# A change to a kernel

A Trainium2 kernel in Tile. Each change is traced through the code before it is run; then its result is given, and at the end why.

## The inputs

From the reference program:

~~~python
D_MODEL = 1024
BATCH = 1
SEQ = 1024
DEPTH = 2
CHUNK = 64
N_EVEN = (DEPTH + 1) // 2
N_ODD = DEPTH // 2
NORM_EPS = 1e-6
RW_WIDTH = D_MODEL // 2
RW_HEAD = 64
RW_HEADS = RW_WIDTH // RW_HEAD
RW_DECAY_LORA = 64
RW_AAA_LORA = 64
RW_GATE_LORA = 128
RW_COLS = 3 * RW_WIDTH + RW_DECAY_LORA + RW_AAA_LORA + RW_GATE_LORA
RW_LN_EPS = 64e-5
MB_WIDTH = D_MODEL // 2
MB_HEAD = 64
MB_HEADS = MB_WIDTH // MB_HEAD
MB_GROUPS = 2
MB_STATE = 128
MB_CONV = 4
MB_CONV_CH = MB_WIDTH + 2 * MB_GROUPS * MB_STATE
MB_COLS = MB_WIDTH + MB_CONV_CH + MB_HEADS
MB_NORM_EPS = 1e-5
EVEN_COLS = RW_COLS + MB_COLS
EVEN_OUT = RW_WIDTH + MB_WIDTH
ML_HEADS = 8
ML_V_WIDTH = D_MODEL
ML_QK_WIDTH = D_MODEL // 2
ML_DV = ML_V_WIDTH // ML_HEADS
ML_DQK = ML_QK_WIDTH // ML_HEADS
ML_GATE_CAP = 15.0
ODD_COLS = 2 * ML_QK_WIDTH + 2 * ML_V_WIDTH + 2 * ML_HEADS
N_MEM = 256
XA_HEADS = 4
XA_HEAD = D_MODEL // XA_HEADS
D_FF = 4 * D_MODEL
kernel_name = 'hybrid_rwkv7_mamba2_mlstm_trunk'
~~~

The reference program's inputs, by name, type and shape:

~~~text
x: float32 [1, 1024, 1024]
mem: float32 [1, 256, 1024]
norm_mix_pre: float32 [2, 1024]
norm_mix_post: float32 [2, 1024]
norm_xa_pre: float32 [2, 1024]
norm_xa_post: float32 [2, 1024]
norm_mem: float32 [2, 1024]
norm_ff_pre: float32 [2, 1024]
norm_ff_post: float32 [2, 1024]
xa_wq: float32 [2, 1024, 1024]
xa_wk: float32 [2, 1024, 1024]
xa_wv: float32 [2, 1024, 1024]
xa_wo: float32 [2, 1024, 1024]
ff_up: float32 [2, 1024, 4096]
ff_down: float32 [2, 4096, 1024]
ev_w_in: float32 [1, 1024, 3336]
ev_w_out: float32 [1, 1024, 1024]
rw_mu: float32 [1, 1792]
rw_w0: float32 [1, 512]
rw_w2: float32 [1, 64, 512]
rw_a0: float32 [1, 512]
rw_a2: float32 [1, 64, 512]
rw_g2: float32 [1, 128, 512]
rw_k_k: float32 [1, 512]
rw_k_a: float32 [1, 512]
rw_r_k: float32 [1, 8, 64]
rw_ln_w: float32 [1, 512]
rw_ln_b: float32 [1, 512]
mb_conv_w: float32 [1, 4, 1024]
mb_conv_b: float32 [1, 1024]
mb_dt_bias: float32 [1, 8]
mb_A_log: float32 [1, 8]
mb_D: float32 [1, 8]
mb_norm_w: float32 [1, 512]
ml_w_in: float32 [1, 1024, 3088]
ml_w_out: float32 [1, 1024, 1024]
ml_b_gates: float32 [1, 16]
ml_norm_w: float32 [1, 1024]
~~~

## The kernel

This version passes the check below. Parts that the changes do not touch are left out, as marked.

~~~python
import math
from contextlib import ExitStack
import numpy as np
import concourse.bass as bass
import concourse.tile as tile
from concourse import mybir
from concourse._compat import with_exitstack
F32 = mybir.dt.float32
BF16 = mybir.dt.bfloat16
F32R = mybir.dt.float32r
AF = mybir.ActivationFunctionType
ALU = mybir.AluOpType
P = 128
T = 1024
D = 1024
NT = T // P
NK = D // P
CH = 64
NCH = T // CH
NORM_EPS = 1e-6
RW_LN_EPS = 64e-5
MB_EPS = 1e-5
GATE_CAP = 15.0
CDEC = math.exp(-0.5)
C_ID, C_ONE, C_MU, C_CAU, C_LEV = 0, 128, 256, 384, 512
C_N = 576
Q_MU, Q_W0, Q_A0, Q_KK, Q_KA, Q_RK, Q_LW, Q_LB, Q_CW, Q_CB, Q_MBN, Q_MLN, Q_S = 0, 14, 18, 22, 26, 30, 34, 38, 42, 74, 82, 86, 94
Q_N = 97
def const_table():
    c = np.zeros((P, C_N), np.float32)
    p = np.arange(P)
    s = p % CH
    t = np.arange(CH)
    c[:, C_ID:C_ID + P] = np.eye(P)
    c[:, C_ONE:C_ONE + P] = (p[:, None] // CH) == (p[None, :] // CH)
    c[:, C_MU:C_MU + CH] = s[:, None] < t[None, :]
    c[:, C_MU + CH:C_MU + 2 * CH] = s[:, None] <= t[None, :]
    c[:, C_LEV:C_LEV + CH] = ((s[:, None] // 32) % 2 == 1) & ((t[None, :] // 32) % 2 == 0)
    c[:, C_CAU:C_CAU + P] = p[:, None] <= p[None, :]
    return c
def row_bcast(ap, n, parts=P):
    return bass.AP(ap.tensor, ap.offset, [[0, parts], [1, n]])
class Trunk:
    def __init__(self, ctx, tc, A):
# ... lines 45 to 56 left out
        self.wr = self.pool(ctx, "wr", 2)
        self.pm = ctx.enter_context(tc.tile_pool(name="pm", bufs=2, space=bass.MemoryType.PSUM))
# ... lines 59 to 61 left out
        self.dram = ctx.enter_context(tc.tile_pool(name="scratch", bufs=1, space=bass.MemoryType.DRAM))
        on = self.ed.tile([P, D], F32, name=self.n("on"), tag="xn")
        nc.vector.memset(on[0:1, 0:P], 1.0)
        g = self.ed.tile([P, D], F32, name=self.n("gain"), tag="gain")
        nc.gpsimd.dma_start(g[0:1, :], A["norm_mem"][0:1, :])
        self.m0 = [self.ed.tile([P, D], F32, name=self.n("x"), tag="xo") for _ in range(2)]
# ... lines 68 to 73 left out
        self.ct = self.cp.tile([P, C_N], F32, name="ct")
        nc.gpsimd.dma_start(self.ct[:, C_ID:C_ID + P], A["consts"][:, C_ID:C_ID + P])
        nc.sync.dma_start(self.ct[:, C_ID + P:], A["consts"][:, C_ID + P:])
        self.pc = self.cp.tile([P, Q_N], F32, name="pc")
        nc.sync.dma_start(self.pc[:], A["pcols"])
        self.nh = self.cp.tile([P, 8], F32, name="nh")
# ... lines 80 to 82 left out
    def n(self, s):
        self.uid += 1
        return f"{s}_{self.uid}"
    def pool(self, ctx, name, bufs=1, side=None):
        return ctx.enter_context(self.tc.tile_pool(name=self.n(name), bufs=bufs, reuse_waits="tile", side=side))
    def scratch(self, shape, dt=F32):
        nm = self.n("scr")
        return self.dram.tile(shape, dt, name=nm, tag=nm)
    def xtp(self, pool):
        return [pool.tile([P, NK, T], F32R, name=self.n(s), tag=s) for s in ("xth", "xtl")]
    def w8(self, pool):
        t = [pool.tile([P, 2, 1024], F32R, name=self.n("w8"), tag=f"w{k}") for k in range(NK)]
        return [(x[:, 0, :], x[:, 1, :]) for x in t]
    def psd(self):
        return self.pd.tile([P, 1024], F32, name=self.n("pd"), tag="pd")
    def narrow(self, on):
        self.px.close()
        pool = lambda n, b: self.px.enter_context(self.tc.tile_pool(name=self.n(n), bufs=b, space=bass.MemoryType.PSUM))
        self.pd = self.ph = self.pq = None
        if on:
            self.ph, self.pq = pool("ph", 3), pool("pq", 1)
        else:
            self.pd = pool("pd", 2)
    def psu(self):
        return self.psd() if self.ph is None else self.ph.tile([P, 512], F32, name=self.n("ph"), tag="ph")
    def psm(self, chain=False, pre=False):
        if chain and self.pq is not None:
            return self.pq.tile([P, 512], F32, name=self.n("pq"), tag="pq")
        self.ps_n += 1
        tag = "pk" if (chain or pre if self.ps_apart else self.ps_n % 2) else "pm"
        return self.pm.tile([P, 512], F32, name=self.n("pm"), tag=tag)
    def bg(self, gen, lat=0.0, first=False, ahead=0):
        s = [self.pt + lat, gen, self.pt, ahead]
        if first:
            self.streams.insert(0, s)
        else:
            self.streams.append(s)
    def _ready(self, s):
        r = s[0]() if callable(s[0]) else s[0]
        return None if r is None else max(r, s[2])
    def _step(self, s):
        self.cur = s
        try:
            if s[3]:
                with self.tc.high_priority(s[3]):
                    y = next(s[1])
            else:
                y = next(s[1])
            s[0] = y if callable(y) else self.pt + y * self.lag
            s[2] = self.pt
        except StopIteration:
            self.streams.remove(s)
    def tick(self):
        again = True
        while again:
            again = False
            for s in self.streams:
                r = self._ready(s)
                if r is not None and r <= self.pt:
                    self._step(s)
                    again = True
                    break
    def until(self, cond):
        while not cond():
            best = None
            for s in self.streams:
                r = self._ready(s)
                if r is not None and (best is None or r < best[0]):
                    best = (r, s)
            assert best is not None, "streams wait for each other"
            self.pt = max(self.pt, best[0])
            self._step(best[1])
    def drain(self):
        self.until(lambda: not self.streams)
    def mm(self, out, lhsT, rhs, start=True, stop=True):
        n = 1
        for _, c in rhs.ap[1:]:
            n *= c
        if lhsT.dtype == F32R:
            self.pt += max(0.1225, n / 2400 + 0.003)
        else:
            self.pt += max(0.1, 4 * n / 2400 + 0.02)
        self.nc.tensor.matmul(out, lhsT=lhsT, rhs=rhs, start=start, stop=stop)
    def tr(self, out, in_, ident=None):
        self.pt += 0.1225
        self.nc.tensor.transpose(out, in_, self.ident if ident is None else ident)
    def mm3(self, out, a, b, start, stop):
        self.mm(out, a[0], b[0], start, False)
        self.mm(out, a[0], b[1], False, False)
        self.mm(out, a[1], b[0], False, stop)
        self.tick()
    def split(self, hi, lo, src):
        self.nc.scalar.activation(hi, src, AF.Copy)
        self.nc.vector.tensor_tensor(lo, src, hi.bitcast(F32), ALU.subtract)
    def weights(self, src, scale=None, zero=None, into=None, raw=None):
        nc = self.nc
        self.raw_n += 1
        pool = self.wx if self.wx is not None and self.raw_n % 3 == 0 else self.wr
        if raw is None:
            raw = pool.tile([P, 1024], F32, name=self.n("wr"), tag="wr")
# ... lines 183 to 187 left out
        if into is None:
            w = self.wb.pop(0) if isinstance(self.wb, list) else self.wb
            w = w.tile([P, 2, 1024], F32R, name=self.n("wb"), tag="wb")
# ... lines 191 to 199 left out
    def wstream(self, specs, ahead=1):
        got = []
        def load(i):
            while len(got) <= min(i, len(specs) - 1):
                s = specs[len(got)]
                got.append(self.weights(**s) if isinstance(s, dict) else self.weights(s))
        def get(i):
            load(i + ahead)
            w, got[i] = got[i], None
            return w
        get.load = load
        return get
    def fm_half(self, ps, w, xt, h):
        sl = slice(512 * h, 512 * h + 512)
        for k in range(NK):
            c = slice(128 * k, 128 * k + 128)
            self.mm3(ps[:, sl], (w[0][:, c], w[1][:, c]), (xt[0][:, k, sl], xt[1][:, k, sl]), k == 0, k == NK - 1)
    def fm(self, w, xt):
        ps = self.psd()
        for h in range(2):
            self.fm_half(ps, w, xt, h)
        return ps
    def fm_two(self, ws, xt, cond):
        pss = [self.psd() for _ in ws]
        for h in range(2):
            if h:
                self.until(cond)
            for ps, w in zip(pss, ws):
                self.fm_half(ps, w, xt, h)
        return pss
    def rstd(self, ss, n, eps, cols=1):
        nc = self.nc
        r1 = self.sm.tile([P, cols], F32, name=self.n("r1"), tag=f"r1{cols}")
        nc.gpsimd.tensor_scalar(r1[:], ss, 1.0 / n, eps, ALU.mult, ALU.add)
        r2 = self.sm.tile([P, cols], F32, name=self.n("r2"), tag=f"r2{cols}")
        nc.gpsimd.tensor_tensor(r2[:], r1[:], self.nh[:, :cols], ALU.pow)
        return r2
    def rms(self, src, junk, n=1024):
        ss = self.sm.tile([P, 1], F32, name=self.n("ss"), tag="ss")
        self.nc.scalar.activation(junk, src, AF.Square, accum_out=ss[:])
        return self.rstd(ss[:], n, NORM_EPS)
    def gain(self, row):
        g = self.ed.tile([P, D], F32, name=self.n("gain"), tag="gain", bufs=2)
        self.nc.sync.dma_start(g[:], row_bcast(row, D))
        return g
    def transpose_split(self, x, hi, lo):
        for h in range(2):
            ps = self.psm()
            for j in range(4):
                self.tr(ps[:, 128 * j:128 * j + 128], x[:, 512 * h + 128 * j:512 * h + 128 * j + 128])
            v = ps[:].rearrange("p (k t) -> p k t", t=128)
            self.split(hi[:, 4 * h:4 * h + 4, :], lo[:, 4 * h:4 * h + 4, :], v)
    def prenorm(self, x, gain, xn=None):
        if xn is None:
            xn = self.ed.tile([P, D], F32, name=self.n("xn"), tag="xn")[:]
        r = self.rms(x[:], xn)
        self.nc.vector.scalar_tensor_tensor(xn, x[:], r[:], gain[:], ALU.mult, ALU.mult)
        return xn
    def postnorm(self, ps, xsrc, xdst, gain, y=None, xo=None, last=False):
        nc = self.nc
        if xo is None:
            xo = self.ed.tile([P, D], F32, name=self.n("xo"), tag="xo")
            nc.sync.dma_start(xo[:], xsrc)
        if y is None:
            y = self.ed.tile([P, D], F32, name=self.n("y"), tag="xn")[:]
        H = [slice(0, 512), slice(512, 1024)]
        if not isinstance(ps, list):
            ps = [ps[:, h] for h in H]
        ss = self.sm.tile([P, 2], F32, name=self.n("ssh"), tag="ssh")
        for i, (p, h) in enumerate(zip(ps, H)):
            j = self.ed.tile([P, 512], BF16, name=self.n("j"), tag="xj", bufs=1)
            nc.scalar.activation(j[:], p, AF.Square, scale=1.0 / 32, accum_out=ss[:, i:i + 1])
            nc.vector.tensor_tensor(y[:, h], p, gain[:, h], ALU.mult)
        r1 = self.sm.tile([P, 1], F32, name=self.n("r1"), tag="r11")
        nc.gpsimd.tensor_scalar(r1[:], ss[:, 0:1], ss[:, 1:2], NORM_EPS, ALU.add, ALU.add)
        r = self.sm.tile([P, 1], F32, name=self.n("r2"), tag="r21")
# ... lines 276 to 284 left out
    def load_norm(self, src, gain, tiles, cond, free, done, x=None):
        yield cond
        if x is None:
            x = self.ed.tile([P, D], F32, name=self.n("x"), tag="xo")
            self.nc.sync.dma_start(x[:], src)
        xn = self.prenorm(x, gain)
        yield 6.5
        yield lambda: 0.0 if free() else None
        hi, lo = tiles()
        self.transpose_split(xn, hi, lo)
        done[0] += 1
    def tail_norm(self, xo, gain, hi, lo, done, lat=5.0, xn=None):
        xn = self.prenorm(xo, gain, xn)
        yield lat
        self.transpose_split(xn, hi, lo)
        done[0] += 1
    def memside(self, l, KP, VP, p1, p2, wx, ahead):
        nc, A = self.nc, self.A
        self.wx = wx
        mh, ml = [p1.tile([P, NK, 256], F32R, name=self.n(s), tag=s) for s in ("mh", "ml")]
        g, x = (self.g0, self.m0) if l == 0 else (self.gain(A["norm_mem"][l]), (None, None))
        done = [0]
        for mt in range(2):
            sl = slice(128 * mt, 128 * mt + 128)
            self.bg(self.load_norm(A["mem"][0, sl, :], g, lambda sl=sl: (mh[:, :, sl], ml[:, :, sl]), lambda: 0.0, lambda: True, done, x[mt]))
        self.tick()
        if l == 0:
            self.until(lambda: done[0] == 2)
        ws = self.wstream([A["xa_wkT"][l, j] for j in range(NK)] + [A["xa_wqT"][l, 128 * j:128 * j + 128, :] for j in range(NK)]
                          + [A["xa_wvT"][l, j] for j in range(NK)] + [A["xa_wo"][l, 128 * j:128 * j + 128, :] for j in range(NK)], ahead)
        self.until(lambda: done[0] == 2)
        U = 512 if self.ph is not None else 1024
        for i in range(2):
            th, tl = [p1.tile([P, NK, 256], F32R, name=self.n(s), tag=s) for s in ("th", "tl")]
# ... lines 319 to 331 left out
            for h in range(4):
                w = [ws(w0 + 2 * h), ws(w0 + 1 + 2 * h)]
                for mt in range(2):
                    c = slice(128 * mt, 128 * mt + 128)
                    o = p2.tile([P, 1024], F32, name=self.n("mo"), tag="mo")
                    for q in range(1024 // U):
                        ps = self.psu()
                        for z in range(U // 512 if i else U // 256):
                            for kt in range(2):
# ... lines 341 to 344 left out
                                else:
                                    x = 512 * mt + U // 2 * q + 128 * z
                                    self.mm3(ps[:, 256 * z:256 * z + 256], (w[kt][0][:, x:x + 128], w[kt][1][:, x:x + 128]), (th[:, j, :], tl[:, j, :]), kt == 0, kt == 1)
                        if mt == 1 and q == 0:
                            ws.load(w0 + 2 * h + 2)
                        nc.scalar.activation(o[:, U * q:U * q + U], ps[:, :U], AF.Copy, scale=1.0 if i else 1.0 / 16)
# ... lines 351 to 356 left out
    def mix_tile(self, ps, col, out, pool):
        nc = self.nc
        sh = pool.tile([P, T], F32, name=self.n("sh"), tag="cv")
        v = (lambda x: x.rearrange("p (c t) -> p c t", t=CH)) if len(out.shape) == 3 else lambda x: x
        nc.gpsimd.memset(sh[:, 0:1], 0.0)
        nc.scalar.activation(out, v(ps[:]), AF.Copy, scale=self.omu[:, col:col + 1])
        nc.scalar.activation(sh[:, 1:], ps[:, :T - 1], AF.Copy, scale=self.pc[:, Q_MU + col:Q_MU + col + 1])
        nc.vector.tensor_tensor(out, out, v(sh[:]), ALU.add)
    def newton(self, x, y, u, eng=None):
        nc = self.nc
        nc.vector.tensor_tensor(u, x, y, ALU.mult)
        nc.vector.tensor_tensor(u, u, y, ALU.mult)
        nc.vector.tensor_scalar(u, u, -0.5, 1.5, ALU.mult, ALU.add)
        nc.vector.tensor_tensor(y, y, u, ALU.mult)
    def rw_pair(self, p, km, rm, va, lora, wa, rm64, pool, pt, S):
# ... lines 372 to 374 left out
        nt = lambda s: self.ed.tile([P, T], F32, name=self.n(s), tag=s)
        H = (slice(0, 512), slice(512, 1024))
# ... lines 377 to 385 left out
        L = nt("xo")
        v3 = lambda x: x.rearrange("p (c t) -> p c t", t=CH)
        nc.vector.tensor_tensor_scan(L[:], rm64[:], sg[:], 0.0, mul, add)
        rkw = self.sm.tile([P, P], F32, name=self.n("rkw"), tag="rkw", bufs=1)
# ... lines 390 to 396 left out
        u = pt.tile([P, T], F32, name=self.n("u"), tag="tmp")
# ... lines 398 to 401 left out
        bk = pool.tile([P, NCH, 3, CH], F32, name=self.n("bk"), tag="bk")
        va.append(pool.tile([P, NCH, 4, CH], F32, name=self.n("va"), tag="va"))
# ... lines 404 to 440 left out
        for g in range(4):
# ... lines 442 to 447 left out
            AB = pt.tile([P, 2, 4, P], F32, name=self.n("AB"), tag="tmp")
# ... lines 449 to 451 left out
            for i in range(2):
                tm = pool.tile([P, 4, P], F32, name=self.n("tm"), tag=f"tm{i}")
# ... lines 454 to 461 left out
    def rw_inverse(self, q, pool, pt, S):
        nc = self.nc
        yield lambda: 0.0 if self.rw_done[0] >= 2 * q + 2 else None
        B = 32
        block = lambda s: self.ed.tile([P, B, B], F32, name=self.n(s), tag="xo") if q else pool.tile([P, B, B], F32, name=self.n(s), tag=s)
# ... lines 467 to 478 left out
        for i in range(1, B):
            if i < 8 and i % 4 == 1 or i >= 8:
                pr = pt.tile([P, B, B], F32, name=self.n("pr"), tag="tmp")
# ... lines 482 to 496 left out
    def rw_chunk(self, c, S, pool, sgd, g2):
# ... lines 498 to 501 left out
        NB = 2
        q4 = lambda v: v.rearrange("p (a t) -> p a t", a=4)
        nt = lambda s, b=None: pool.tile([P, 4, CH], F32, name=self.n(s), tag=s, bufs=b)
# ... lines 505 to 511 left out
        AB = pool.tile([P, 4, 2, P], F32, name=self.n("cAB"), tag="cAB")
        self.ld2(AB[:], S["ABK"][c])
        BK = pool.tile([P, 4, 2, CH], F32, name=self.n("cBK"), tag="cBK")
        self.ld2(BK[:].rearrange("p a j t -> p a (j t)"), S["TM"][0, c])
        UV = pool.tile([P, 4, 2, CH], F32, name=self.n("cUV"), tag="cUV")
# ... lines 517 to 529 left out
        X = nt("cR")
# ... lines 531 to 541 left out
        R = akv
        if S0 is not None:
# ... lines 544 to 547 left out
            R = nt("cR")
# ... lines 549 to 557 left out
        if c < NCH - 1:
# ... lines 559 to 562 left out
            S1 = pool.tile([P, 4, CH], F32, name=self.n("S"), tag="S")
# ... lines 564 to 571 left out
        if x == 0:
            if self.rp_done[0] < w - 1:
                yield lambda: 0.0 if self.rp_done[0] >= w - 1 else None
            self.yw = pool.tile([P, 8, CH], F32, name=self.n("yw"), tag="yw")
# ... lines 576 to 587 left out
    def rw_post(self, w, yw, S, sgd, g2):
# ... lines 589 to 591 left out
        t1 = self.ed.tile([P, 2, 512], F32, name=self.n("pt"), tag="xo")
        sq = self.ed.tile([P, 8, CH], F32, name=self.n("pt"), tag="xn")
# ... lines 594 to 596 left out
        st = self.sm.tile([P, 2, 8], F32, name=self.n("st"), tag="st")
# ... lines 598 to 618 left out
    def yts(self, w):
        if w not in self.yt:
            self.yt[w] = [self.yp.tile([P, NK, P], F32R, name=self.n(s), tag=s) for s in ("yth", "ytl")]
            self.yt_n[w] = 0
        return self.yt[w]
    def yt_part(self, w):
        self.yt_n[w] += 1
        self.yt_t[w] = self.pt + 1.5
    def mb_conv(self, i, ps, pool, S):
        nc, pc = self.nc, self.pc
        e = pool.tile([P, T], F32, name=self.n("ce"), tag="cv")
        col = lambda k: pc[:, Q_CW + 4 * i + k:Q_CW + 4 * i + k + 1]
        nc.scalar.activation(e[:], ps[:], AF.Identity, scale=col(3), bias=pc[:, Q_CB + i:Q_CB + i + 1])
        sg = pool.tile([P, T], F32, name=self.n("cs"), tag="cv")
        nc.scalar.copy(sg[:], ps[:])
        for d in (1, 2, 3):
            nc.vector.scalar_tensor_tensor(e[:, d:], sg[:, :T - d], col(3 - d), e[:, d:], ALU.mult, ALU.add)
        nc.scalar.activation(sg[:], e[:], AF.Sigmoid)
        nc.gpsimd.tensor_tensor(e[:], e[:], sg[:], ALU.mult)
        self.st1(S["XBC"][:, :, i, :].rearrange("w p t -> p w t"), e[:].rearrange("p (w t) -> p w t", t=P))
    def rm128(self, pool):
        r = pool.tile([8, T], F32, name=self.n("rm128"), tag="tmp")
        self.nc.gpsimd.memset(r[:], 1.0)
        self.nc.gpsimd.memset(r[:].rearrange("p (w t) -> p w t", t=P)[:, :, 0:1], 0.0)
        return r
    def mb_dt(self, ps, pool, S):
        nc, pc = self.nc, self.pc
        nt = lambda s: pool.tile([8, T], F32, name=self.n(s), tag="cv")
        A8 = self.sm.tile([8, 1], F32, name=self.n("A8"), tag="A8")
# ... lines 648 to 661 left out
    def mb_z(self, i, ps, pool, S):
        nc = self.nc
        e = pool.tile([P, T], F32, name=self.n("ze"), tag="cv")
        nc.scalar.copy(e[:], ps[:])
        sg = pool.tile([P, T], F32, name=self.n("zs"), tag="cv")
        nc.scalar.activation(sg[:], ps[:], AF.Sigmoid)
        nc.gpsimd.tensor_tensor(e[:], e[:], sg[:], ALU.mult)
        self.st1(S["Z"][:, :, i, :].rearrange("w p t -> p w t"), e[:].rearrange("p (w t) -> p w t", t=P))
    def mb_window(self, w, S, Db, pool):
# ... lines 671 to 675 left out
        nt = lambda s: pool.tile([P, 512], F32, name=self.n(s), tag=s, bufs=1)
        yield lambda: 0.0 if self.mw_s[0] >= w else None
        xbc = pool.tile([P, 8, P], F32, name=self.n("xbc"), tag="xbc", bufs=1)
# ... lines 679 to 681 left out
        aB = pool.tile([P, 8, P], F32, name=self.n("aB"), tag="aB", bufs=1)
        ad = S["AD"][0, :, ws]
        self.ld2(aB[:], bass.AP(ad.tensor, ad.offset, [[0, P], [T, 8], [1, P]]))
        a8 = pool.tile([8, 2, P], F32, name=self.n("a8"), tag="a8", bufs=1)
# ... lines 686 to 690 left out
        aT = self.sm.tile([P, 2, 8], F32, name=self.n("aT"), tag="aT")
# ... lines 692 to 695 left out
        xdt, y = nt("xdt"), pool.tile([P, 512], F32, name=self.n("my"), tag="my")
# ... lines 697 to 703 left out
        Bt = pool.tile([P, 2, P], F32, name=self.n("Bt"), tag="Bt", bufs=1)
        nc.scalar.copy(Bt[:].rearrange("p g n -> p (g n)"), ps[:, :256])
        CB = pool.tile([P, 2, P], F32, name=self.n("CB"), tag="CB", bufs=1)
        cau = ct[:, C_CAU:C_CAU + P]
        nc.vector.tensor_tensor(CB[:], ps[:, 256:].rearrange("p (g t) -> p g t", g=2), cau.unsqueeze(1).broadcast_to([P, 2, P]), mul)
        ea = self.sm.tile([P, 3, 8], F32, name=self.n("ea"), tag="ea")
# ... lines 710 to 713 left out
        G = aB
# ... lines 715 to 724 left out
        if w < NT - 1:
# ... lines 726 to 729 left out
            M1 = pool.tile([P, 512], F32, name=self.n("M"), tag="M")
# ... lines 731 to 754 left out
        ss = self.sm.tile([P, 2], F32, name=self.n("ss2"), tag="ss2")
# ... lines 756 to 770 left out
    def mix_join(self, w, S):
        yield lambda: 0.0 if self.op_done[0] >= w - 1 and self.mw_done[0] >= w and self.rp_done[0] > w and self.mb_done[0] > w else None
        y = self.wr.tile([P, NK, P], F32, name=self.n("yr"), tag="wr")
        nc = self.nc
        self.ld2(y[:].rearrange("p (a k) t -> p a (k t)", a=2), S["Y"][w].rearrange("a p t -> p a t"))
        yield 3.0
        yt = self.yts(w)
        self.split(yt[0][:], yt[1][:], y[:])
        self.yt_part(w)
        self.mw_done[0] += 1
    def outproj(self, ws, wo, x_in, x_out, gain):
        yts = [self.yt.pop(w) for w in ws]
        H = (slice(0, 512), slice(512, 1024))
# ... lines 784 to 791 left out
        for w, hv in zip(ws, halves):
            self.postnorm(hv, x_in[P * w:P * w + P, :], x_out[P * w:P * w + P, :], gain)
            self.op_done[0] += 1
    def mixer0(self, xt, near, sides, prev, x_in, x_out, cond, mem):
        nc, A, pc = self.nc, self.A, self.pc
        S = {"AR0": self.scratch([NCH, P, 4, CH]), "AR1": self.scratch([NCH, P, 4, CH]), "BV": self.scratch([NT, P, 4, P]),
             "ABK": self.scratch([NCH, P, 4, 2, P]), "TM": self.scratch([2, NCH, P, 4, P]), "T": self.scratch([2, NCH, P, 4, CH]),
             "Y": self.scratch([NT, 2, P, 512]), "XBC": self.scratch([NT, P, 8, P]), "Z": self.scratch([NT, P, 4, P]), "AD": self.scratch([2, 8, T])}
        self.S0 = self.M0 = None
        self.km_free, self.v_free, self.v_done, self.mw_s = [0], [0], [0], [0]
        self.S_c, self.S_t, self.inv_t = 0, 0.0, 0.0
        self.rw_done, self.inv_done, self.ck_done, self.mw_done, self.mb_done = [0], [0], [0], [0], [0]
        self.yt, self.yt_n, self.yt_t = {}, {}, {}
        self.rp_done, self.op_done = [0], [0]
        far = ExitStack()
        self.wb = self.pool(near, "wb", 2, sides[0])
        pt = self.pool(near, "tmp", 2, sides[0])
        pq = self.pool(far, "mq", 1, sides[1])
        self.omu = pq.tile([P, 14], F32, name="omu")
        nc.vector.tensor_scalar(self.omu[:], pc[:, Q_MU:Q_MU + 14], -1.0, 1.0, ALU.mult, ALU.add)
        self.oka = pq.tile([P, 4], F32, name="oka")
        nc.vector.tensor_scalar(self.oka[:], pc[:, Q_KA:Q_KA + 4], -1.0, 1.0, ALU.mult, ALU.add)
        self.PC = pq.tile([P, 4, NCH], F32, name="PC")
        sgd = pq.tile([P, T], F32, name="sgd")
# ... lines 816 to 826 left out
        lora = p1.tile([P, T], F32, name="lora")
        w2 = [ws(0), ws(1)]
        pss = self.fm_two(w2, xt, cond)
        wa = p1.tile([P, 512], F32, name="wa")
        nc.sync.dma_start(wa[0:64, :], A["rw_w2"][0])
        nc.sync.dma_start(wa[64:128, :], A["rw_a2"][0])
        rm64 = p1.tile([P, T], F32, name="rm64")
        nc.gpsimd.memset(rm64[:], 1.0)
        nc.gpsimd.memset(rm64[:].rearrange("p (c t) -> p c t", t=CH)[:, :, 0:1], 0.0)
        zt = p1.tile([P, 256], F32, name="zt")
        nc.vector.memset(zt[:], 0.0)
        def zeros():
            for c in range(0, NCH, 4):
                for i in range(2):
                    nc.sync.dma_start(S["T"][i, c:c + 4].rearrange("c p a t -> p c (a t)"), zt[:].unsqueeze(1).broadcast_to([P, 4, 256]))
                    yield 12.0
# ... lines 843 to 850 left out
        def chunks():
            yield lambda: 0.0 if self.rw_done[0] == 4 and self.inv_done[0] >= 1 else None
            c1.close()
            closed[0] = 1
            self.ps_apart = True
            p = self.pool(far, "w2", 2, sides[1])
            g2 = p.tile([P, 512], F32, name="g2", bufs=1)
# ... lines 858 to 863 left out
            Db = p.tile([P, 8], F32, name="Db", bufs=1)
            nc.sync.dma_start(Db[:], row_bcast(A["mb_D"][0], 8))
            for w in range(NT):
                self.bg(self.mb_window(w, S, Db, p))
            for w in range(NT):
                self.bg(self.mix_join(w, S))
        dense, closed = [0], [0]
        self.bg(chunks())
        ws.load(2)
        for n_, i in enumerate(order[2:]):
# ... lines 874 to 876 left out
            if i < 8:
                self.until(lambda: self.km_free[0] >= i % 4 - 1)
                t = p2.tile([P, T], F32, name=self.n("km"), tag="km" if i > 3 else "rm", bufs=2)
# ... lines 880 to 914 left out
    def mix_end(self, l, near, far, sides, pw, src, scales, x_in, x_out):
        wo = self.w8(pw)
        n = [0]
        def load():
            for k in range(NK):
                self.weights(src[0, P * k:P * k + P, :], scale=scales[k], into=wo[k])
                n[0] += 1
                yield 1.2
# ... lines 923 to 925 left out
        self.until(lambda: n[0] == NK)
        for ws in ([(0,)] if l == 0 else [(0, 1)]) + [(w,) for w in range(1 + l, NT)]:
            self.until(lambda: self.yt_n.get(ws[-1]) == 1)
            self.pt = max(self.pt, self.yt_t[ws[-1]])
# ... lines 930 to 932 left out
    def ml_gates(self, ps, pool, S):
        nc, pc = self.nc, self.pc
        mul, add, sub = ALU.mult, ALU.add, ALU.subtract
        nt = lambda s, n=8: pool.tile([n, T], F32, name=self.n(s), tag=s, bufs=1)
        gs = nt("gs", 40)
        bg = self.sm.tile([40, 1], F32, name=self.n("bg"), tag="bg")
# ... lines 939 to 943 left out
        nc.scalar.activation(e[32:40], e[32:40], AF.Exp, scale=-1.0)
        nc.scalar.activation(e[32:40], e[32:40], AF.Ln, bias=1.0)
        nc.vector.scalar_tensor_tensor(e[32:40], gs[32:40], 0.0, e[32:40], ALU.min, sub)
        lf = nt("lf")
        nc.sync.dma_start(lf[:], e[32:40, :])
        li = gs[0:8, :]
        m = nt("gm")
        nc.vector.tensor_tensor_scan(m[:], lf[:], li, 0.0, add, ALU.max)
        rm = nt("rm")
        nc.gpsimd.memset(rm[:], 1.0)
        w8 = lambda x: x.rearrange("p (w t) -> p w t", t=P)
        nc.gpsimd.memset(w8(rm[:])[:, :, 0:1], 0.0)
        b = nt("gb")
        nc.vector.tensor_tensor_scan(b[:], rm[:], lf[:], 0.0, mul, add)
        bm = nt("bm")
        nc.vector.tensor_tensor(bm[:], b[:], m[:], sub)
        nc.sync.dma_start(S["G"][0], bm[:])
        lb = lf
        nc.vector.tensor_tensor(lb[:], li, b[:], sub)
        nc.sync.dma_start(S["G"][2], lb[:])
        si = nt("rm")
        mp = self.sm.tile([8, 8], F32, name=self.n("mp"), tag="mp")
        nc.vector.memset(mp[:], 0.0)
        nc.vector.tensor_copy(mp[:, 1:8], w8(m[:])[:, 0:7, P - 1])
        nc.vector.tensor_tensor(w8(si[:]), w8(bm[:]), mp[:].unsqueeze(2).broadcast_to([8, 8, P]), add)
        nc.scalar.activation(si[:], si[:], AF.Exp)
        nc.sync.dma_start(S["G"][1], si[:])
        ws = nt("gb")
        nc.vector.tensor_tensor(w8(ws[:]), w8(lb[:]), w8(bm[:])[:, :, P - 1:P].broadcast_to([8, 8, P]), add)
        nc.scalar.activation(ws[:], ws[:], AF.Exp)
        nc.sync.dma_start(S["G"][3], ws[:])
        nc.scalar.activation(m[:], m[:], AF.Exp, scale=-1.0)
        nc.sync.dma_start(S["G"][4], m[:])
    def ml_window(self, w, S, pool):
        nc, ct = self.nc, self.ct
        mul, add = ALU.mult, ALU.add
        ws = slice(P * w, P * w + P)
        yield lambda: 0.0 if self.mw_done[0] >= w - 1 else None
        qk = pool.tile([P, 2, 4, P], F32, name=self.n("qk"), tag="qk")
        nc.sync.dma_start(qk[:], S["QK"][w])
        v1 = pool.tile([P, 8, P + 1], F32, name=self.n("v1"), tag="v1")
        nc.gpsimd.memset(v1[:, :, P:P + 1], 1.0)
        nc.sync.dma_start(v1[:, :, 0:P], S["V"][w].rearrange("p (h v) -> p h v", h=8))
        G = pool.tile([P, 8, P], F32, name=self.n("G"), tag="G")
        ap = S["G"][0, :, ws]
        nc.sync.dma_start(G[:], bass.AP(ap.tensor, ap.offset, [[0, P], [T, 8], [1, P]]))
        sib = pool.tile([P, 4, P], F32, name=self.n("sib"), tag="sib")
        for j in range(2):
            ap = S["G"][1, j:8, ws]
            nc.sync.dma_start(sib[CH * j:CH * j + CH], bass.AP(ap.tensor, ap.offset, [[0, CH], [2 * T, 4], [1, P]]))
        g3 = pool.tile([8, 3, P], F32, name=self.n("g3"), tag="g3")
        nc.sync.dma_start(g3[:], S["G"][2:5, :, ws].rearrange("a h t -> h a t"))
        yield 5.0
        yield lambda: 0.0 if self.mw_y[0] >= w else None
        ps = self.psm()
        for i in range(3):
            self.tr(ps[:, 8 * i:8 * i + 8], g3[:, i, :], self.ident[0:8, 0:8])
        gT = self.sm.tile([P, 3, 8], F32, name=self.n("gT"), tag="gT")
        nc.vector.tensor_copy(gT[:].rearrange("p a h -> p (a h)"), ps[:, 0:24])
        for h in range(8):
            nc.vector.tensor_scalar(G[:, h, :], G[:, h, :], gT[:, 0, h:h + 1], 1.0, add, ALU.min)
        nc.scalar.activation(G[:], G[:], AF.Exp)
        cau = ct[:, C_CAU:C_CAU + P].unsqueeze(1)
        nc.gpsimd.tensor_tensor(G[:], G[:], cau.broadcast_to([P, 8, P]), mul)
        qs = pool.tile([P, 4, P], F32, name=self.n("qs"), tag="qs", bufs=1)
        if w > 0:
            nc.vector.tensor_tensor(qs[:], qk[:, 0], sib[:], mul)
        hs = lambda h: slice(CH * (h % 2), CH * (h % 2) + CH)
        ps = self.psm()
        for a in range(4):
            self.tr(ps[:, P * a:P * a + P], qk[:, 1, a, :])
        kw = pool.tile([P, 8, CH], F32, name=self.n("kw"), tag="kw", bufs=1)
        if w < NT - 1:
            nc.vector.tensor_tensor(kw[:], ps[:].rearrange("p (h c) -> p h c", h=8), gT[:, 1, :].unsqueeze(2).broadcast_to([P, 8, CH]), mul)
        yield 5.5
        pss = [self.psm() for _ in range(2)]
        for h in range(8):
            i = h // 2
            self.mm(pss[h % 2][:, P * i:P * i + P], qk[hs(h), 1, i, :], qk[hs(h), 0, i, :])
        for g, ps in enumerate(pss):
            gv = G[:, g:8:2, :]
            nc.vector.tensor_tensor(gv, gv, ps[:].rearrange("p (h t) -> p h t", h=4), mul)
        yield lambda: 0.0 if self.C_w == w else None
        C0 = self.C0
        if w < NT - 1:
            C1 = pool.tile([P, 4, P + 1], F32, name=self.n("C"), tag="C")
            for g0, gn in ((0, 2), (2, 2)):
                ps = self.psm()
                pv = ps[:, :gn * (P + 1)].rearrange("p (a v) -> p a v", v=P + 1)
                for i in range(gn):
                    for j in range(2):
                        h = 2 * (g0 + i) + j
                        self.mm(pv[hs(h), i, :], kw[:, h, :], v1[:, h, :])
                if C0 is None:
                    nc.vector.tensor_copy(C1[:, g0:g0 + gn, :], pv)
                else:
                    for i in range(gn):
                        a = g0 + i
                        nc.vector.scalar_tensor_tensor(C1[:, a, :], C0[:, a, :], sib[:, a, P - 1:P], pv[:, i, :], mul, add)
            self.C0, self.C_w = C1, w + 1
        yield 0.5
        yield lambda: 0.0 if self.mw_done[0] >= w and self.o_done[0] > w else None
        y = self.ed.tile([P, 8, P], F32, name=self.n("ly"), tag="xn")
        so = self.ed.tile([P, 8, P], F32, name=self.n("so"), tag="xo")
        nc.sync.dma_start(so[:].rearrange("p h v -> p (h v)"), S["O"][w])
        dn = self.sm.tile([P, 2, 8], F32, name=self.n("dn"), tag="dn")
        for g0, gn in ((0, 3), (1, 3), (6, 1), (7, 1)):
            ps = self.psm()
            pv = ps[:, :gn * (P + 1)].rearrange("p (h v) -> p h v", v=P + 1)
            for i in range(gn):
                h = g0 + 2 * i
                self.mm(pv[:, i, :], G[:, h, :], v1[:, h, :], True, C0 is None)
                if C0 is not None:
                    self.mm(pv[:, i, :], qs[hs(h), h // 2, :], C0[hs(h), h // 2, :], False, True)
            c = slice(g0, g0 + 2 * gn - 1, 2)
            nc.vector.tensor_scalar(dn[:, 0, c], pv[:, :, P], -1.0, None, mul)
            nc.vector.tensor_tensor(dn[:, 0, c], dn[:, 0, c], pv[:, :, P], ALU.max)
            nc.vector.tensor_tensor(dn[:, 0, c], dn[:, 0, c], gT[:, 2, c], ALU.max)
            nc.vector.reciprocal(dn[:, 1, c], dn[:, 0, c])
            nc.vector.tensor_tensor(y[:, c, :], pv[:, :, 0:P], dn[:, 1, c].unsqueeze(2).broadcast_to([P, gn, P]), mul)
        self.mw_y[0] += 1
        ss = self.sm.tile([P, 8], F32, name=self.n("ss8"), tag="ss8")
        for h in range(8):
            nc.scalar.activation(G[:, h, :], y[:, h, :], AF.Square, accum_out=ss[:, h:h + 1])
        r = self.rstd(ss[:], P, NORM_EPS, 8)
        for h in range(8):
            nc.vector.scalar_tensor_tensor(y[:, h, :], y[:, h, :], r[:, h:h + 1], so[:, h, :], mul, mul)
        yield 12.0
        yield lambda: 0.0 if self.op_done[0] >= w - 1 else None
        yt = self.yts(w)
        self.transpose_split(y[:].rearrange("p h v -> p (h v)"), yt[0], yt[1])
        self.yt_part(w)
        self.mw_done[0] += 1
    def mixer1(self, xt, near, sides, prev, x_in, x_out, cond, _):
        nc, A, pc = self.nc, self.A, self.pc
        S = {"QK": self.scratch([NT, P, 2, 4, P]), "V": self.scratch([NT, P, D]), "O": self.scratch([NT, P, D]), "G": self.scratch([5, 8, T])}
        self.C0, self.C_w = None, 0
        self.mw_done, self.mw_y, self.o_done = [0], [0], [0]
        self.yt, self.yt_n, self.yt_t = {}, {}, {}
        self.rp_done, self.op_done = [0], [0]
        far = ExitStack()
        wa = self.wb
        wb = self.pool(near, "wb", 4, sides[0])
        self.wb = 5 * [wa] + 5 * [wb]
        def gates(raw):
            rv = raw[:].rearrange("p (k c) -> p k c", c=P)
            nc.sync.dma_start(rv[:, :, 0:8], A["ml_g"][:, :, 0:8])
            nc.sync.dma_start(rv[:, :, 32:40], A["ml_g"][:, :, 8:16])
        vo = lambda b: [A["ml_vo"][b, j] for j in range(4)]
        ws = self.wstream(vo(0) + vo(1) + [dict(src=None, zero=gates)] + [A["ml_fm"][i] for i in range(8)] + vo(2) + vo(3), 2)
        ws.load(1)
        def block(b, i0):
            wj = [ws(i0 + j) for j in range(4)]
            for t in range(NT):
                ts = slice(P * t, P * t + P)
                self.until(lambda: cond(t + 1))
                ps = self.psm()
                for k in range(NK):
                    c = slice(512 * (k % 2), 512 * (k % 2) + 512)
                    self.mm3(ps[:], (xt[0][:, k, ts], xt[1][:, k, ts]), (wj[k // 2][0][:, c], wj[k // 2][1][:, c]), k == 0, k == NK - 1)
                o = self.ed.tile([P, 512], F32, name=self.n("vo"), tag="gain")
                nc.scalar.activation(o[:], ps[:], AF.Copy if b < 2 else AF.Sigmoid)
                nc.sync.dma_start(S["V" if b < 2 else "O"][t, :, 512 * (b % 2):512 * (b % 2) + 512], o[:])
                if b == 3:
                    self.o_done[0] = t + 1
        for b in range(2):
            block(b, 4 * b)
        prev.close()
        wc = self.pool(near, "wc", 2, sides[0])
        self.wb += 2 * ([wc, wc] + 4 * [wb]) + [wc, wc, wb]
        with ExitStack() as ctx:
            p1 = self.pool(ctx, "l1", 1, sides[1])
            p2 = self.pool(ctx, "l2", 2, sides[1])
            self.ml_gates(self.fm(ws(8), xt), p1, S)
            for i in range(8):
                ps = self.fm(ws(9 + i), xt)
                q = p2.tile([P, T], F32, name=self.n("q"), tag="q")
                nc.scalar.activation(q[:], ps[:], AF.Copy, scale=1.0 if i < 4 else 1.0 / math.sqrt(CH))
                nc.sync.dma_start(S["QK"][:, :, i // 4, i % 4, :].rearrange("w p t -> p w t"), q[:].rearrange("p (w t) -> p w t", t=P))
        p2 = self.pool(far, "o2", 2, sides[1])
        self.yp = self.pool(far, "yt", 2, sides[1])
        for w in range(NT):
            self.bg(self.ml_window(w, S, p2))
        for b in range(2, 4):
            block(b, 9 + 4 * b)
        near.close()
        near = ExitStack()
        pw = self.pool(near, "w8", 1, sides[0])
        sc = [pc[:, Q_MLN + k:Q_MLN + k + 1] for k in range(NK)]
        return self.mix_end(1, near, far, sides, pw, A["ml_w_out"], sc, x_in, x_out)
    def xa_begin(self, l, near, sides, x_in):
        pq = self.pool(near, "xq", 2, sides[0])
        g = self.gain(self.A["norm_xa_pre"][l])
        done, hl = [0], []
        def pre(t):
            h = []
            def tiles():
                h.extend(pq.tile([P, NK, 128], F32R, name=self.n(s), tag=s) for s in ("sh", "sl"))
                return h
            hl.append(h)
            cond = lambda: 0.0 if self.mw_done[0] >= NT-1 and self.op_done[0] > t and done[0] > t - 2 else None
            self.bg(self.load_norm(x_in[128 * t:128 * t + 128, :], g, tiles, cond, lambda: used[0] > t - 2, done))
        used = [0]
        for t in range(NT):
            pre(t)
        return pq, done, hl, used
    def xattn(self, l, near, sides, pw, xa, x_in, x_out, KP, VP):
        nc, A = self.nc, self.A
        pq, done, hl, used = xa
        p1 = self.pool(near, "xp", 1, sides[0])
        far = ExitStack()
        kc = ExitStack()
        kp = self.w8(self.pool(kc, "kp", 1, sides[1]))
        for k in range(NK):
            self.weights(KP[k], into=kp[k])
        def pt(t):
            h = [pq.tile([P, NK, 128], F32R, name=self.n(s), tag=s) for s in ("sh", "sl")]
            hl.append(h)
            def gen():
                yield lambda: p_t[t] if t in p_t else None
                self.transpose_split(pr[t], h[0], h[1])
                pdone[0] += 1
                p_r[t] = self.pt + 1.5
            self.bg(gen())
        p_t, p_r, pdone, pr = {}, {}, [0], []
        vp = None
        def scores(ts):
            self.until(lambda: done[0] > ts[-1])
            pss = [self.psd() for t in ts]
            for k in range(NK):
                for t, ps in zip(ts, pss):
                    for hh in range(2):
                        sl = slice(512 * hh, 512 * hh + 512)
                        self.mm3(ps[:, sl], (hl[t][0][:, k, :], hl[t][1][:, k, :]), (kp[k][0][:, sl], kp[k][1][:, sl]), k == 0, k == NK - 1)
            return pss
        pss = scores((0, 1))
        for t in range(NT):
            ps = pss[t] if t < 2 else scores((t,))[0]
            used[0] += 1
            if t + 2 >= NT:
                pt(t + 2 - NT)
            if vp is None:
                vp = self.w8(pw)
            self.weights(VP[t], into=vp[t], raw=self.ed.tile([P, 1024], F32, name=self.n("vr"), tag="gain"))
            mx = self.sm.tile([P, 4], F32, name=self.n("mx"), tag="mx")
            nc.vector.tensor_reduce(mx[:], ps[:].rearrange("p (h m) -> p h m", m=256), mybir.AxisListType.X, ALU.max, negate=True)
            sm = self.sm.tile([P, 4], F32, name=self.n("sm"), tag="sm")
            pr.append(self.wr.tile([P, 1024], F32, name=self.n("p"), tag="wr") if t < 2 else p1.tile([P, 1024], F32, name=self.n("p"), tag=f"p{t}"))
            for h4 in range(4):
                c = slice(256 * h4, 256 * h4 + 256)
                nc.scalar.activation(pr[t][:, c], ps[:, c], AF.Exp, bias=mx[:, h4:h4 + 1], accum_out=sm[:, h4:h4 + 1])
            rs = self.sm.tile([P, 4], F32, name=self.n("rs"), tag="rs")
            nc.vector.reciprocal(rs[:], sm[:])
            pv = pr[t][:].rearrange("p (h m) -> p h m", m=256)
            nc.gpsimd.tensor_tensor(pv, pv, rs[:].unsqueeze(2).broadcast_to([P, 4, 256]), ALU.mult)
            p_t[t] = self.pt + 6.0
        kc.close()
        qx = self.pool(far, "xt", 1, sides[1])
        xt = self.xtp(qx)
        g_post = self.gain(A["norm_xa_post"][l])
        g_ff = self.gain(A["norm_ff_pre"][l])
        fin = [0]
        for t in range(NT):
            ts = slice(128 * t, 128 * t + 128)
            self.until(lambda: pdone[0] > t)
            self.pt = max(self.pt, p_r[t])
            h, lo = hl[NT + t]
            ps = self.psd()
            for hh in range(2):
                sl = slice(512 * hh, 512 * hh + 512)
                for k in range(NK):
                    self.mm3(ps[:, sl], (h[:, k, :], lo[:, k, :]), (vp[k][0][:, sl], vp[k][1][:, sl]), k == 0, k == NK - 1)
            if t + 2 < NT:
                pt(t + 2)
            self.until(lambda: fin[0] >= t - 1)
            xo = self.postnorm(ps[:], x_in[ts, :], x_out[ts, :], g_post)
            self.bg(self.tail_norm(xo, g_ff, xt[0][:, :, ts], xt[1][:, :, ts], fin, 9.0))
        self.until(lambda: fin[0] >= 4)
        near.close()
        return xt, qx, far, lambda n=NT: fin[0] >= n
    def mlp(self, l, xt, qx, side, x_in, x_out, cond, l_next=None):
        nc, A = self.nc, self.A
        NC = 16
        KC = 4096 // NC // P
        ca, ctx = ExitStack(), ExitStack()
        p1 = self.pool(ca, "fp", 1, side)
        self.wb = self.pool(ca, "wb", 5, side)
        pu = self.pool(ctx, "fu", 4, side)
        acc = p1.tile([P, NT, D], F32, name=self.n("acc"))
        g_post = self.gain(A["norm_ff_post"][l])
        specs = []
        for c in range(NC):
            specs += [A["ff_upT"][l, KC * c + j] for j in range(KC)]
            specs += [A["ff_down"][l, P * (KC * c + j):P * (KC * c + j) + P, :] for j in range(KC)]
        ws = self.wstream(specs, 1)
        fin = [0]
        def act(ps):
            r = self.ed.tile([P, T], F32, name=self.n("ur"), tag="xn")
            nc.scalar.activation(r[:], ps[:], AF.Relu)
            nc.vector.tensor_tensor(r[:], r[:], r[:], ALU.mult)
            u = pu.tile([P, 2, T], F32R, name=self.n("u"), tag="u")
            self.split(u[:, 0, :], u[:, 1, :], r[:])
            return u
        def up(c):
            if c == 0:
                us = [act(ps) for ps in self.fm_two([ws(0), ws(1)], xt, cond)]
            else:
                us = [act(self.fm(ws(2 * KC * c + j), xt)) for j in range(KC)]
            return us
        def down(ps, t, h, us, wd, first, last):
            ts, sl = slice(128 * t, 128 * t + 128), slice(512 * h, 512 * h + 512)
            n = len(us)
            for j in range(n):
                self.mm3(ps[:], (us[j][:, 0, ts], us[j][:, 1, ts]), (wd[j][0][:, sl], wd[j][1][:, sl]), first and j == 0, last and j == n - 1)
        def add(ps, t, h, c):
            sl = slice(512 * h, 512 * h + 512)
            if c == 0:
                nc.vector.tensor_copy(acc[:, t, sl], ps[:])
            else:
                nc.vector.tensor_tensor(acc[:, t, sl], ps[:], acc[:, t, sl], ALU.add)
        def finish(t):
            ts = slice(P * t, P * t + P)
            yield lambda: 0.0 if l_next is None or fin[0] >= t - 1 else None
            y = self.ed.tile([P, T], F32, name=self.n("yn"), tag="xn")
            xo = self.postnorm(acc[:, t, :], x_in[ts, :], x_out[ts, :], g_post, y[:], xres[t], t == NT - 1)
            if l_next is not None:
                yield from self.tail_norm(xo, g_next, xt_next[0][:, :, ts], xt_next[1][:, :, ts], fin, 9.0)
        wds = lambda c: [ws(2 * KC * c + KC + j) for j in range(KC)]
        us = up(0)
        for c in range(NC - 2):
            wd = wds(c)
            nxt = up(c + 1)
            for t in range(NT):
                for h in range(2):
                    ps = self.psm()
                    down(ps, t, h, us, wd, True, True)
                    add(ps, t, h, c)
            us = nxt
        wd = wds(NC - 2)
        nxt = up(NC - 1)
        wd2 = wds(NC - 1)
        xt_next = g_next = None
        xres = [None] * NT
        if l_next is not None:
            xt_next = self.xtp(qx)
            g_next = self.gain(A["norm_mix_pre"][l_next])
        else:
            xl = self.xtp(qx)[0].bitcast(F32)
            nc.sync.dma_start(xl[:], x_in.rearrange("(t p) d -> p t d", p=P))
            xres = [xl[:, t, :] for t in range(NT)]
        th = [(t, h) for t in range(NT) for h in range(2)]
        pss = [self.psm() for _ in range(3)]
        for ps, (t, h) in zip(pss, th):
            down(ps, t, h, us, wd, True, False)
        for n_, (t, h) in enumerate(th):
            if n_ < len(pss):
                ps = pss[n_]
            else:
                ps = self.psm()
                down(ps, t, h, us, wd, True, False)
            down(ps, t, h, nxt, wd2, False, True)
            add(ps, t, h, NC)
            if h == 1:
                self.bg(finish(t))
                self.tick()
        ctx.close()
        if l_next is None:
            self.drain()
        return xt_next, lambda n=NT: fin[0] >= n, ca
    def run(self, out):
        A, nc = self.A, self.nc
        KP = [self.scratch([NK, P, 1024]) for _ in range(2)]
        VP = [self.scratch([NK, P, 1024]) for _ in range(2)]
        xs = [A["x"][0]] + [self.scratch([T, D]) for _ in range(5)] + [out[0]]
        near = ExitStack()
        xt = self.xtp(self.pool(near, "xt", 1, "left"))
        with ExitStack() as ctx:
            self.wb = self.pool(ctx, "wb", 4, "right")
            g = self.gain(A["norm_mix_pre"][0])
            done = [0]
            p1, p2 = self.pool(ctx, "mp", 1, "right"), self.pool(ctx, "mq", 2, "right")
            for t in range(NT):
                ts = slice(P * t, P * t + P)
                self.bg(self.load_norm(A["x"][0, ts, :], g, lambda ts=ts: (xt[0][:, :, ts], xt[1][:, :, ts]),
                                       lambda t=t: 0.0 if self.pt > 15 and done[0] > t - 2 else None, lambda: True, done))
            self.memside(0, KP[0], VP[0], p1, p2, self.pool(ctx, "wx", 1, "right"), 2)
        cond = lambda n=NT: done[0] >= n
        prev = ExitStack()
        mem = lambda *pools: self.memside(1, KP[1], VP[1], *pools, 1)
        for l in range(2):
            sides = ("left", "right")[::1 - 2 * l]
            near, pw, xa = (self.mixer0, self.mixer1)[l](xt, near, sides, prev, xs[3 * l], xs[3 * l + 1], cond, mem)
            xt, qx, far, cond = self.xattn(l, near, sides, pw, xa, xs[3 * l + 1], xs[3 * l + 2], KP[l], VP[l])
            xt, cond, prev = self.mlp(l, xt, qx, sides[0], xs[3 * l + 2], xs[3 * l + 3], cond, 1 if l == 0 else None)
            near = far
        prev.close()
        near.close()
_SHAPE = (1, T, D)
@with_exitstack
def tile_hybrid_trunk(ctx, tc, args, out):
    Trunk(ctx, tc, args).run(out)
def _layout(i):
# ... lines 1346 to 1348 left out
    W = i["ev_w_in"][0]
# ... lines 1350 to 1368 left out
    W = i["ml_w_in"][0]
# ... lines 1370 to 1374 left out
def kernel(**inputs):
# ... lines 1376 to 1379 left out
    for name, a in _layout(inputs).items():
        arrays[f"in_{name}_dram"] = a
        args[name] = nc.dram_tensor(f"in_{name}_dram", a.shape, mybir.dt.from_np(a.dtype), kind="ExternalInput").ap()
    out = nc.dram_tensor("out_0_dram", _SHAPE, F32, kind="ExternalOutput").ap()
# ... lines 1384 to 1388 left out
~~~

## The check

Each version is built for the chip and then run in the instruction-level simulator with its race detector on. The run must end, and the outputs must be finite and agree with the reference within bounds. A version can fail by a data race, a semaphore race, a deadlock, NaN or inf, wrong values, a read of memory that it has not written, or a refusal by the build. The simulator fills memory that was never written with NaN and refuses most reads of bytes that still belong to an earlier tile. Tile gives a tile its slot at its first write; tiles of one tag take their slots in the order in which the code first writes them, while other ready work may be reordered; a deadlock over slots is found when the kernel is built. The race detector takes semaphore waits and drains, with what follows from them, as order. Queue order serves between TensorE's matmuls and transposes, except in the row-tile case below; on another engine it does not order a compute instruction's write after an earlier compute instruction's read, whatever the distance. It also counts as data races, when nothing orders them, two engines on one PSUM bank and 32-partition quadrant, reads included; two matmuls from different row tiles of one tiling mode into one bank and quadrant; and two Pool instructions in which different Q7 cores both read or both write the same 16 partitions, the cores being counted from each operand's start partition. A wait on an engine's compute instruction covers its earlier compute instructions. Most reads of SBUF or PSUM bytes last written under another tensor's name are refused, padding included.

## Change 1, to the kernel above

~~~diff
--- before.py
+++ after.py
@@ -1141,7 +1141,7 @@
                 h.extend(pq.tile([P, NK, 128], F32R, name=self.n(s), tag=s) for s in ("sh", "sl"))
                 return h
             hl.append(h)
-            cond = lambda: 0.0 if self.mw_done[0] >= NT-1 and self.op_done[0] > t and done[0] > t - 2 else None
+            cond = lambda: 0.0 if self.mw_done[0] >= 1 and self.op_done[0] > t and done[0] > t - 2 else None
             self.bg(self.load_norm(x_in[128 * t:128 * t + 128, :], g, tiles, cond, lambda: used[0] > t - 2, done))
         used = [0]
         for t in range(NT):
~~~

### Trace

1. The diff has one hunk, in `xa_begin`. The start condition of each `load_norm` stream drops from `self.mw_done[0] >= NT-1` (7) to `>= 1`. It touches when `x` (ed, tag `xo`) and `xn` (ed, tag `xn`) are first written relative to other tiles of those tags. It also moves the DRAM read `x_in[128*t:...]`, the `sh`/`sl` tiles of pool `xq`, and the `psm` tiles of `transpose_split`. No shape, operand or index changes.

2. Could the earlier DRAM read overtake its writer? The read of row block t stays behind `self.op_done[0] > t`. `op_done` rises after `self.postnorm(hv, x_in[...], x_out[P * w:P * w + P, :], gain)`, and that `x_out` is the `x_in` here. The read is issued after the write in code, so Tile orders it. That closes the data question.

3. What does a stream hold, and for how long? `load_norm` writes `x` and `xn` in `prenorm`, yields 6.5, then stops at `free()`, which is `used[0] > t - 2`. Only afterwards does `self.transpose_split(xn, hi, lo)` read `xn`. With `used[0] = 0`, t=0 needs 0 > -2 and t=1 needs 0 > -1, so both go through. t=2 needs 0 > 0 and t=3 needs 0 > 1, and both stop. `used[0] += 1` stands only in `xattn`, after `scores`, which is after the whole mixer. The start gate `done[0] > t - 2` admits t=2 (done ≥ 1) and t=3 (done = 2), and refuses t=4 (2 > 2). Two `xn` tiles can therefore be parked until `xattn`.

4. Layer 1 by hand. `ml_window` w finishes only under `self.op_done[0] >= w - 1`, so windows 0 and 1 can finish before any outproj and `mw_done` may be 2 at its start. The new gate is then already open and `op_done` alone decides. First trip is ws=(0,1): `op_done` becomes 2, load_norm 0 and 1 write `xn`, transpose after 6.5, and `done` = 2. Outproj 2 makes `op_done` 3, and load_norm 2 parks its `xn`. Outproj 3 makes it 4, and load_norm 3 parks its `xn`.

5. Who writes tag `xn` after that? Window w allocates `y = self.ed.tile([P, 8, P], ..., tag="xn")` once `mw_done >= w`. Window 5 completes only with `op_done >= 4`, so window 6's `y` follows outproj 3, and window 7's needs `op_done >= 5` through window 6. The parked t=2 is ahead of both; t=3 starts at the same `op_done` = 4 and is at least ahead of window 7. `postnorm` also takes `xn` for blocks 4 to 7.

6. Under the old gate, `mw_done >= 7` means window 6 is complete. Window 7's stream was appended earlier, so `tick` finds it first and its `y` precedes the parked tiles. Only postnorm tiles came afterwards. Their slot wait does not directly hold up window data, since outproj's matmuls read `yt`, not `xn`.

7. Can the scheduler release the parked tiles early by reordering? The splits after the transposes of t=2 write `sh`/`sl` of pool `xq` (bufs 2), whose slots belong to t=0 and t=1 until the matmuls of `scores((0, 1))` have read them. Those matmuls read `kp`, opened as `self.pool(kc, "kp", 1, sides[1])`: eight tiles of 8 KiB, 64 KiB per partition. The mixer's far pools `o2` and `yt` are also on `sides[1]`. `mix_end` receives `far`; where it closes is in left-out lines, but it is not returned to `xattn`, which makes its own. With that space reused, `kp` waits for the last tiles of `o2`, including window 7's `G` and `v1`.

8. The cycle: window 7's `y` waits for a parked `xn` slot; that slot waits for the t=2 or t=3 transposes. The transposes' `psm` tiles are later in their tags than window 7's, and those are drained by the write to `y`, which closes the loop.

9. How many slots has `xn`? The `ed` pool's bufs stand in left-out lines. `self.m0` holds two `xo` tiles at once and `gain` states `bufs=2`, which fits a depth of two. With three the parked pair would leave one free, which is the main uncertainty.

10. Layer 0 has the same parking, with `rw_post` taking `sq` from tag `xn`. Its gates are partly left out, so nothing further is rested on it.

11. Weighing: the DRAM order closes, and no operand changed. The slot cycle on `xn` in layer 1 follows from code order rather than timing if the tag has two slots. The forecast is a deadlock found when the kernel is built.

Verdict before the run: it deadlocks (chance of passing: 13 in 100).

### Result

The version deadlocked.

~~~text
DeadlockException: Deadlock detected!
Tile vr_2839_17909 (needed by I-17910, InstDMACopy from kernel.py::187) is waiting for a slot of tag 'gain' of pool 'edge_3' (bufs=2); all of that tag's slots are held by gain_2577_16463, gain_2579_16468.
Tile wr_2823_17779 (needed by I-17780, InstDMACopy from kernel.py::187) is waiting for a slot of tag 'wr' of pool 'wr_4' (bufs=2); all of that tag's slots are held by wr_2821_17771, wr_2822_17775.
Tile pm_2755_17408 (needed by I-17409, InstMatmult from kernel.py::168) is waiting for a slot of tag 'pk' of pool 'pm' (bufs=2); all of that tag's slots are held by pm_2748_17344, pm_2750_17368.
Tile pm_2758_17426 (needed by I-17427, InstMatmult from kernel.py::168) is waiting for a slot of tag 'pm' of pool 'pm' (bufs=2); all of that tag's slots are held by pm_2749_17356, pm_2751_17376.
Tile ly_2745_17340 (needed by I-17355, InstTensorTensor from kernel.py::1063) is waiting for a slot of tag 'xn' of pool 'edge_3' (bufs=2); all of that tag's slots are held by xn_2685_17018, xn_2722_17213.
Tile so_2775_17520 (needed by I-17521, InstDMACopy from kernel.py::1048) is waiting for a slot of tag 'xo' of pool 'edge_3' (bufs=2); all of that tag's slots are held by so_2746_17341, xo_2760_17435.
If the tiles on a line above must be live at the same time, raise bufs= for their tag or give some of them another tag.
  line 1384, in kernel: with tile.TileContext(nc, schedule_with_timeline_sim=True) as tc:
~~~

## Trying a fix

Steps 3 to 8 found this fault: `ly_2745` waits for tag `xn` (bufs=2), held by `xn_2685` and `xn_2722`, likely blocks 2 and 3 parked at `free()`. Only those blocks need a later gate, opened after every window has given up its `y`; blocks 0 and 1 keep the early start.

~~~diff
--- before.py
+++ after.py
@@ -1142,5 +1142,5 @@
                 return h
             hl.append(h)
-            cond = lambda: 0.0 if self.mw_done[0] >= 1 and self.op_done[0] > t and done[0] > t - 2 else None
+            cond = lambda: 0.0 if self.mw_done[0] >= (1 if t < 2 else NT) and self.op_done[0] > t and done[0] > t - 2 else None
             self.bg(self.load_norm(x_in[128 * t:128 * t + 128, :], g, tiles, cond, lambda: used[0] > t - 2, done))
         used = [0]
~~~

Blocks 0 and 1 pass `free()` at once, so their `xn` tiles last only until their transposes. Blocks 2 and 3 can park only once `mw_done` is 8, after window 7 has transposed its `y`; only postnorm tiles can follow. The count 8 is reached in both layers before the last outproj. The risk left is a window's `y` falling between the start and the transposes of blocks 0 and 1, yet the failing build seems to have got past those. Chance of passing: 84 in 100.

The patched version passed the check.

The run confirms that the gate split by block builds and gives right values; the patched version was not run on a chip. That "likely blocks 2 and 3" held the slots remains a reading. The patch cures the fault for the check and keeps the early start of blocks 0 and 1. It gives up that of blocks 2 and 3, in both layers, and asks 8 where the original asked 7.

## Why change 1 failed

Tiles of one tag are first written in code order, as the check's text says. A tile whose release stands behind a later tile of its tag, here by way of PSUM tags that are ordered in the same way, can therefore stop the build. Before the change the count of 7 meant that window 6 was complete, and window 7's stream stood ahead in `tick`, which likely sufficed.

On a chip. The build stops while the instructions are being ordered, so no program exists and nothing reaches a chip.

The trace in hindsight. Steps 3 to 5 decided it. The waiting `ly_2745_17340` belongs to window 6 at the latest, since a later window's `so_2775_17520` also waits; step 8 speaks of window 7. Step 8's loop, through PSUM, is the one that the message supports most directly: `pm_2748` to `pm_2751` match the four `psm` tiles whose results go into `y`. That `kp` waits for window tiles rests on the left-out closing of `far`, and no line names `kp`, but the `wr` line fits it. Counting names back from `vr_2839` over eight `w8` tiles and two `pd` tiles makes `wr_2821` to `wr_2828` the eight loads of `KP`, and the first two are held as if their writes into `kp` could not run. Step 9 guessed the depth from `m0`; the message settles `bufs=2`. Step 10's doubt about layer 0 is not what was reported.

To carry over. When a gate that starts a prefetch is loosened, count the tiles it writes before its next stop. Check whether they can fill the tag's slots while a later tile of the same tag must be written before any of them can be released, following PSUM tags as well.
